# A change to a kernel

A Trainium2 kernel in raw Bass. Each change is traced through the code before it is run; then its result is given, and at the end why.

## The inputs

From the reference program:

~~~python
D_MODEL = 1024
BATCH = 1
SEQ = 256
DEPTH = 2
GRID_W = 64
QBLOCK = 128
NORM_EPS = 1e-6
ROPE_THETA = 10000.0
NEG_INF = -1e30
MLA_HEADS = 8
MLA_Q_RANK = 384
MLA_KV_RANK = 256
MLA_NOPE = 64
MLA_ROPE = 32
MLA_V = 64
DIL_PAIRS = ((128, 1), (512, 4), (2048, 16))
DIL_HALF = 64
DIL_SLOTS = 4
DIL_GROUPS = len(DIL_PAIRS)
DIL_HEADS = DIL_SLOTS * DIL_GROUPS
DIL_HEAD_DIM = 64
GQA_HEADS = 16
GQA_KV_HEADS = 4
GQA_HEAD_DIM = 64
FFN_HIDDEN = -(-8 * D_MODEL // (3 * 256)) * 256
IN_A = MLA_Q_RANK + MLA_KV_RANK + MLA_ROPE
IN_B = 3 * DIL_HEADS * DIL_HEAD_DIM
MIX_IN = IN_A + IN_B
MIX_OUT = MLA_HEADS * MLA_V + DIL_SLOTS * DIL_HEAD_DIM
N_EVEN = (DEPTH + 1) // 2
N_ODD = DEPTH // 2
D_FF = 2816
FFN_RES_WEIGHT = 0.5
GM_WIDTH = 512
GM_GROUPS = 4
GM_CHUNK = 128
RET_HEADS = 4
RET_DK = 64
RET_DV = 128
RET_CHUNK = 128
NSA_HEADS = 8
NSA_KV = 2
NSA_REP = NSA_HEADS // NSA_KV
NSA_DH = 64
CMP_LEN = 32
CMP_STRIDE = 16
CMP_HIDDEN = 128
SLC_BLOCK = 64
N_SELECT = 16
WINDOW = 512
def setup_inputs(seed=0):
    out = dict(first_inputs(seed))
    for name, value in second_inputs(seed + 1).items():
        if name != "x":
            out[name + "_2"] = value
    return out
def setup_inputs(seed=0):
    import zlib
    import numpy as np
    out = dict(_drawn_inputs(seed))
    spreads = {}
    factors = {'mla_q_norm': 8.0,
     'mla_kv_norm': 5.252,
     'mix_norm_c': 5.724,
     'gqa_q_norm': 8.0,
     'gqa_k_norm': 8.0}
    for name, (base, spread) in spreads.items():
        noise = np.random.default_rng([zlib.crc32(name.encode()), seed]).standard_normal(out[name].shape)
        drawn = base * np.exp(spread * noise) if base else spread * noise
        out[name] = __import__('jax').numpy.asarray(drawn.astype(out[name].dtype))
    for name, factor in factors.items():
        out[name] = (out[name] * factor).astype(out[name].dtype)
    return out
~~~

## The kernel

This version passes the check below. Parts that the changes do not touch are left out, as marked.

~~~python
from contextlib import ExitStack
import concourse.bass as bass
import numpy as np
from concourse import mybir
F32 = mybir.dt.float32
F32R = mybir.dt.float32r
ALU = mybir.AluOpType
ACT = mybir.ActivationFunctionType
AX_X = mybir.AxisListType.X
P = 128
S = 256
D = 1024
M = S // P
KC = D // P
TILE = 2048
# ... lines 16 to 31 left out
LAYERS = 2
class Plan:
    def __init__(self):
        self.tile, self.step, self.act, self.dve, self.tb = {}, {}, {}, {}, {}
        self.row, self.side, self.end = {}, {}, {}
        self.rows = self.sides = self.ends = 0
        self.tiles = 0
        self.last_step = []
        self.drains = []
        self.copies = []
    def weights(self, name, drains, steps_per_tile=1):
        self.tile[name], self.step[name] = self.tiles, len(self.drains)
        self.more(drains, steps_per_tile)
    def more(self, drains, steps_per_tile=1):
        for i, who in enumerate(drains):
            if i % steps_per_tile == 0:
                self.tiles += 1
                self.last_step.append(len(self.drains))
            self.last_step[-1] = len(self.drains)
            self.drains.append(who)
    def led_by_pair(self, name, drains, more, pairs=1):
        self.row[name], self.side[name] = self.rows, self.sides
# ... lines 54 to 59 stand in the diff
    def ffn(self, name):
        self.led_by_pair(name, "DD", "DD-" * (NF // 2 - 1) + "-")
        self.sums(name)
    def product(self, name, tiles):
        self.weights(name, "-" * tiles)
        self.sums(name)
    def batches(self, name, who):
        self.tb[name] = len(self.copies)
        self.copies += who
# ... lines 69 to 91 left out
PLAN2 = Plan()
PLAN2.batches("n4", "BBBB")
PLAN2.ffn("fa")
PLAN2.batches("n5", "BBBB")
# ... lines 96 to 106 stand in the diff
TILES = PLAN1.tiles + LAYERS * PLAN2.tiles + 1
# ... lines 108 to 113 stand in the diff
def late_copies(name, who):
    return sum(w in (who, "B") for _, w in LATE[:late_no(name) + 1])
class Numbers:
    def __init__(self, l=None):
        self.l = l
        self.plan = PLAN1 if l is None else PLAN2
# ... lines 120 to 125 left out
        self.step0 = base(len(p1.drains), len(p2.drains))
# ... lines 127 to 129 left out
        self.act0 = base(p1.drains.count("A"), p2.drains.count("A"))
        self.dve0 = base(p1.drains.count("D"), p2.drains.count("D"))
        self.tb0 = base(len(p1.copies), len(p2.copies))
# ... lines 133 to 138 left out
        out.step0 = self.step0 + 6 * pairs
# ... lines 140 to 143 left out
        out.tb0 = self.tb0 + len(n)
# ... lines 145 to 147 left out
    def row(self, stage, pair=0):
        return self.row0 + self.plan.row[stage] + pair + 1
    def side(self, stage):
# ... lines 151 to 153 left out
    def slot(self, tile):
        return (self.tile0_slot + tile) % 3
# ... lines 156 to 163 left out
    def drained(self, step, who):
        n = "".join(self.plan.drains)[:max(step, 0)].count(who)
        return (self.act0 if who == "A" else self.dve0) + n
    def copied(self, tb, who):
        other = "D" if who == "A" else "A"
        copies = self.plan.copies
        if tb < 0:
            return (self.tb_act0 if who == "A" else self.tb_dve0) + tb
        return (self.tb_act0 if who == "A" else self.tb_dve0) + sum(c != other for c in copies[:tb])
    def bank(self, tb):
        return 6 + (self.tb0_parity + tb) % 2
    def quarters(self, stage):
        order = ((0, 0), (0, 1), (1, 0), (1, 1))
        tb = self.plan.tb[stage]
        return [(tb + j, m, q, self.bank(tb + q) if m == 0 else 2 + q) for j, (m, q) in enumerate(order)]
AG_DIL, AG_MLA, AG_GQA, AG_NSA = 0, 6, 10, 18
def tables():
# ... lines 181 to 186 left out
    def halves(a):
        return np.swapaxes(a.reshape(M, P, *a.shape[1:]), 0, 1)
# ... lines 189 to 191 left out
    gc, gs = np.stack([cr, cc], 1), np.stack([sr, sc], 1)
    misc = np.concatenate([np.eye(P, dtype=f32), halves(c).reshape(P, -1), halves(s).reshape(P, -1),
# ... lines 194 to 204 left out
    sl = (f32(2.0) ** (f32(-8.0) * np.arange(1, 9, dtype=f32) / f32(8))).astype(f32)
    k = np.arange(2 * P)[None, :] - P
    nsa = np.empty((P, 8, 2 * P), f32)
# ... lines 208 to 217 left out
    ret = np.stack([np.where(i >= j, np.exp(g * np.maximum(i - j, 0)), 0.0) for g in log_gamma], 1).astype(f32)
    block = np.zeros((P, HN), f32)
    for h in range(HN):
        block[h * NCMP:(h + 1) * NCMP, h] = 1.0
# ... lines 222 to 228 stand in the diff
        def gain_no(n):
            return n if type(n) is int and n < 5 else n - 1
        def at(name, off, cols, dt=F32, shape=None):
            t = nc.alloc_sbuf_tensor_at(name, [P, cols], dt, offset=base[0] + off)
            a = t[:, :]
            if shape:
                names = "abcdef"[:len(shape)]
                a = a.rearrange(f"p ({' '.join(names)}) -> p {' '.join(names)}", **dict(zip(names, shape)))
            return a
        K = 1024
        ctx.enter_context(nc.sbuf_tensor("fence", [P, 207 * 256], F32))
        raw = [at(f"raw{i}", 8 * K * i, TILE) for i in range(3)]
        whi = [at(f"whi{i}", 24 * K + 8 * K * i, TILE, F32R) for i in range(3)]
        wlo = [at(f"wlo{i}", 48 * K + 8 * K * i, TILE, F32R) for i in range(3)]
# ... lines 243 to 245 left out
        yh, yl = ysp[:, 0], ysp[:, 1]
# ... lines 247 to 255 left out
        def little(name, cols, shape=None):
# ... lines 257 to 272 left out
        A = 111 * K
# ... lines 274 to 331 left out
        cbias = tab2[:, 3072:3312].rearrange("p (m h n) -> p m h n", m=M, h=HN)
# ... lines 333 to 345 stand in the diff
        rv = at("rv", A + 39 * K, M * 512, shape=(M, 512))
        rg = at("rg", A + 43 * K, M * 512, shape=(M, 512))
# ... lines 348 to 355 stand in the diff
        kvd = at("kvd", A + 87 * K, 4 * S, shape=(2, 2, S))
# ... lines 357 to 359 left out
        aTh = at("aTh", A + 35 * K, 4 * S, F32R, (4, S))
        aTl = at("aTl", A + 39 * K, 4 * S, F32R, (4, S))
        bTh = at("bTh", A + 87 * K, 4 * S, F32R, (4, S))
        bTl = at("bTl", A + 91 * K, 4 * S, F32R, (4, S))
        cTh = at("cTh", A + 79 * K, 4 * S, F32R, (4, S))
        cTl = at("cTl", A + 83 * K, 4 * S, F32R, (4, S))
# ... lines 366 to 374 left out
        pb = [ctx.enter_context(nc.psum_tensor(f"bank{i}", [P, 512], F32))[:, :] for i in range(8)]
        def sem(name):
            return ctx.enter_context(nc.semaphore(name))
# ... lines 378 to 380 left out
        step_done = sem("step_done")
        drain_act = sem("drain_act")
        drain_dve = sem("drain_dve")
        tb_done = sem("tb_done")
        tb_act = sem("tb_act")
        tb_dve = sem("tb_dve")
# ... lines 387 to 396 left out
        lay_in = sem("lay_in")
# ... lines 398 to 400 left out
        row_done = sem("row_done")
# ... lines 402 to 444 left out
        gm_ready = sem("gm_ready")
# ... lines 446 to 451 left out
        yb_ready = sem("yb_ready")
# ... lines 453 to 455 left out
        co_done = sem("co_done")
# ... lines 457 to 464 stand in the diff
        dve_link = [sem("dve_link0"), sem("dve_link1")]
        N1 = Numbers()
        block = ctx.enter_context(nc.Block())
        def rows3(t, kc, w):
            return t[:, 0:kc * w].rearrange("p (k n) -> p k n", k=kc)
        def bank2(i):
            return pb[i].rearrange("p (a n) -> p a n", a=2)
# ... lines 472 to 475 left out
        def mla_groups():
            out = []
            for q in range(2):
                for m in range(M):
                    i = len(out)
                    hs = [4 * q + h for h in range(4)]
                    out.append(dict(
                        q=[mqT[0:DK1, h, m * P:m * P + P] for h in hs], k=[mkT[0:DK1, h, :] for h in hs],
                        v=lambda h, kt, q=q: mkv[:, kt, 4 * q + h, 64:128], nk=S, p=P0[i % 2], pt=PT0[i % 2],
                        scale=DK1 ** -0.5, bias=None, out=cat_a[:, m, 256 * q:256 * q + 256].rearrange("p (h d) -> p h d", h=4)))
            return out
        def dil_groups():
            out = []
            for m in range(M):
                for g in range(DG):
                    i = len(out)
                    at_ = [(slice(64 * (s % 2), 64 * (s % 2) + 64), 2 * g + s // 2) for s in SLOT_HEADS]
                    out.append(dict(
# ... lines 494 to 496 left out
                        scale=1.0, bias=[dbias[:, 4 * g + 2 * j:4 * g + 2 * j + 2, P * (1 - m):P * (3 - m)] for j in range(2)], out=og[:, m, g, :, :],
# ... lines 498 to 512 left out
        def nsa_groups():
            out = []
            for m in range(M):
                for br in range(2):
                    for x_ in range(2):
# ... lines 518 to 520 left out
                        bias = nbias.rearrange("p (b h) k -> p b h k", b=2)[:, :, 2 * x_:2 * x_ + 2, P * (1 - m):2 * P]
# ... lines 522 to 555 left out
        def _(pool):
# ... lines 557 to 569 left out
            def one(a, i):
                return a[bass.ds(i, 1)].rearrange("a p n -> (a p) n")
            def side_tile(B, stage):
                pool.dma_start(side_of(stage)[1], one(side, B.side(stage))).then_inc(side_in, 16)
# ... lines 574 to 609 left out
            for u in range(5):
# ... lines 611 to 625 left out
                pool.tensor_tensor(gr[:, :, c:c + 256].rearrange("p m (g x f) -> p m g x f", g=8, x=2)[:, :, :, 1, :],
                                   gtp[:, 0], gtp[:, 1], ALU.add).then_inc(gr_pool, 1)
# ... lines 628 to 635 left out
            pool.dma_start(gbc5, gains[5]).then_inc(gain5_in, 16)
            pool.dma_start(tab2, second).then_inc(tab2_in, 16)
# ... lines 638 to 640 left out
            for l in range(LAYERS):
                powers[0] = before + POWERS * l
                n = 5 + 3 * l
# ... lines 644 to 651 stand in the diff
                side_tile(B, "win")
# ... lines 653 to 658 stand in the diff
                for j, op in enumerate((ALU.mult, ALU.add)):
                    for m in range(M):
                        c = slice(1024 + 512 * j, 1536 + 512 * j)
                        pool.tensor_tensor(rnorm[:, m, :], rnorm[:, m, :], lng[:, c], op).then_inc(pool_link, 1)
# ... lines 663 to 674 stand in the diff
                side_tile(B, None)
# ... lines 676 to 678 left out
        def _(pe):
            def three(o, a, b, first, last):
                pe.matmul(o, a[1], b[0], start=first, stop=False)
                pe.matmul(o, a[0], b[1], start=False, stop=False)
                return pe.matmul(o, a[0], b[0], start=False, stop=last)
            def tile_split(B, tile):
                n = B.tile_no(tile) + 1
                pe.wait_ge(hi_made, n)
                pe.wait_ge(lo_made, n)
            def bank_free(B, step, first):
                for s, who in ((drain_act, "A"), (drain_dve, "D")):
                    n = B.drained(step if first else step - 1, who)
                    if type(n) is not int or n > 0:
                        pe.wait_ge(s, n)
            def features(B, tile, kc, w, c0, act, o, late=None, chunks=2):
                s = B.slot(tile)
                hi, lo = rows3(whi[s], kc, w), rows3(wlo[s], kc, w)
                for c in range(chunks):
                    for k in range(kc):
                        if late and c == 0 and k == kc // 2:
                            late()
                        cols = slice(c0 + c * P, c0 + c * P + P)
# ... lines 701 to 714 left out
            def copied(B, n):
                for s, who in ((tb_act, "A"), (tb_dve, "D")):
                    pe.wait_ge(s, B.copied(n, who))
# ... lines 718 to 721 left out
            def batch(B, tb, blocks, rows=P, bank=None):
                if bank is None:
                    bank_used(B, tb)
                o = pb[B.bank(tb) if bank is None else bank]
                for i, b in enumerate(blocks):
                    last = pe.transpose(o[0:rows, i * P:i * P + P], b, ident)
                last.then_inc(tb_done, 1)
# ... lines 729 to 731 left out
            def turn(B, stage, n, m, q):
                tb, _, _, bank = B.quarters(stage)[2 * m + q]
# ... lines 734 to 764 left out
            def product_tile(B, stage, t, act, middle=None):
                tile = B.plan.tile[stage] + t
                tile_split(B, tile)
                s = B.slot(tile)
                hi, lo = rows3(whi[s], 2, 1024), rows3(wlo[s], 2, 1024)
                for j in range(4):
                    if j == 2 and middle:
                        middle()
                    m, c = j // 2, slice(512 * (j % 2), 512 * (j % 2) + 512)
                    tok = slice(m * P, m * P + P)
                    for k in range(2):
                        last = three(pb[2 + j], (act[0][:, 2 * t + k, tok], act[1][:, 2 * t + k, tok]), (hi[:, k, c], lo[:, k, c]),
                                     t == 0 and k == 0, False)
                last.then_inc(step_done, 1)
# ... lines 779 to 800 left out
            def dense(B, stage, i, kind, kc=8, w=256, c0=0, n=256, act=(yh, yl), per_tile=1, bank=None, alone=False, late=None, skipped=0, others=False):
                tile, step = B.plan.tile[stage] + i // per_tile - skipped, B.plan.step[stage] + i
                tile_split(B, tile)
                bank_free(B, step, (i == 0 or alone) and not others)
                o = bank2(i % 2 if bank is None else bank)
                if kind == "F":
                    last = features(B, tile, kc, w, c0, act, o, late, n // P)
                else:
                    last = tokens(B, tile, kc, w, c0, n, act, o, late)
                last.then_inc(step_done, 1)
# ... lines 811 to 1045 left out
            def beside(i):
                if i == 1:
                    dense(B, "gqkv", 5, "T", skipped=1)
                    pe.wait_ge(drain_act, B.drained(B.plan.step["gqkv"] + 5, "A"))
                if i == 2:
                    pe.wait_ge(drain_act, B.drained(B.plan.step["gqkv"] + 6, "A"))
                if i in late_heads:
                    late_batch(f"heads{late_heads[i]}", head_blocks(late_heads[i]))
                if i in outs_turned:
                    late_batch(f"outs{outs_turned[i]}", out_blocks(outs_turned[i]))
                if i == 9:
                    out_copied(0)
                    product_tile(B, "gwo", 0, (yh, yl))
# ... lines 1059 to 1069 left out
            def layer(l):
# ... lines 1071 to 1109 left out
                def retention_out(g):
                    if g == 0:
                        pe.wait_ge(ya_ready, l + 1)
                        pe.wait_ge(drain_act, B.drained(plan.step["win"] + 10, "A"))
# ... lines 1114 to 1118 left out
                def gates_T():
                    pe.wait_ge(drain_act, B.drained(plan.step["win"] + 13, "A"))
# ... lines 1121 to 1124 left out
                def compressed_scores():
                    pe.wait_ge(ng_used, l + 1)
                    pe.wait_ge(drain_dve, B.drained(plan.step["win"] + 15, "D"))
# ... lines 1128 to 1134 left out
                for i in range(2, 17):
# ... lines 1136 to 1153 left out
                            retention_scores(i - 8)
# ... lines 1155 to 1163 stand in the diff
                pe.wait_ge(ro_used, l + 1)
                pe.wait_ge(bd_ready, l + 1)
                for m in range(M):
# ... lines 1167 to 1192 stand in the diff
            for q in range(2):
                turn(Numbers(0), "n4", 5, 0, q)
            for l in range(LAYERS):
                layer(l)
        @block.scalar
        def _(act):
            def split(B, tile):
                s = B.slot(tile)
                act.wait_ge(landed[s], B.landed(tile))
                if B.l is not None or tile >= 3:
                    act.wait_ge(step_done, B.step0 + B.last_step(tile - 3) + 1)
                act.activation(whi[s], raw[s], ACT.Copy).then_inc(hi_made, 1)
            def ahead(B, stage, i, per_tile=1):
                if i % per_tile == 0:
                    split(B, B.plan.tile[stage] + i // per_tile + 2)
# ... lines 1208 to 1210 left out
            def stepped(B, stage, i):
                act.wait_ge(step_done, B.step0 + B.plan.step[stage] + i + 1)
            def hi_T(B, tb, dst, n=512, bank=None):
                act.wait_ge(tb_done, B.tb0 + tb + 1)
# ... lines 1215 to 1217 left out
                act.activation(dst, src, ACT.Copy).then_inc(tb_act, 1)
            def plain_T(B, tb, dst, rows_=P):
                if B.plan.copies[tb] == "A":
                    act.wait_ge(tb_done, B.tb0 + tb + 1)
                    act.activation(dst, pb[B.bank(tb)][0:rows_].rearrange("p (a n) -> p a n", a=dst.shape[1]), ACT.Copy).then_inc(tb_act, 1)
# ... lines 1223 to 1233 left out
            def hi_norm(B, stage, m, q):
                tb, _, _, bank = B.quarters(stage)[2 * m + q]
# ... lines 1236 to 1446 left out
            def outs_high(b):
                act.wait_ge(late_done, late_no(f"outs{b}") + 1)
                act.activation(yh[:, 2 * b:2 * b + 2, :], bank2(0), ACT.Copy).then_inc(late_act, 1)
# ... lines 1450 to 1461 left out
            def layer(l):
# ... lines 1463 to 1468 left out
                for i in range(17):
# ... lines 1470 to 1472 left out
                    if WIN_DRAINS[i] == "A":
                        if i in (0, 10, 12):
                            load_table({0: ACT.Gelu_apprx_tanh, 10: ACT.Silu, 12: ACT.Exp}[i])
                        if i in (0, 4, 8, 10):
                            act.wait_ge(row_done, B.row("win", (0, 4, 8, 10).index(i)))
# ... lines 1478 to 1485 left out
                        else:
                            ins = act.activation(ngT[0:24, :], o[0:24, 0, :], ACT.Exp, scale=-1.0)
                        ins.then_inc(drain_act, 1)
# ... lines 1489 to 1491 left out
# ... lines 1492 to 1530 stand in the diff
                if l < LAYERS - 1:
# ... lines 1532 to 1537 left out
        def _(dve):
# ... lines 1539 to 1548 left out
            def split(B, tile):
                s = B.slot(tile)
                dve.wait_ge(hi_made, B.tile_no(tile) + 1)
                dve.tensor_tensor(wlo[s], raw[s], whi[s].bitcast(F32), ALU.subtract).then_inc(lo_made, 1)
# ... lines 1553 to 1559 left out
            def ahead(B, stage, i, per_tile=1):
                if i % per_tile == 0:
                    split(B, B.plan.tile[stage] + i // per_tile + 2)
            def stepped(B, stage, i):
                dve.wait_ge(step_done, B.step0 + B.plan.step[stage] + i + 1)
            def lo_T(B, tb, dst, hi, n=512, bank=None):
                dve.wait_ge(tb_act, B.copied(tb + 1, "A"))
# ... lines 1567 to 1569 left out
                dve.tensor_tensor(dst, src, hi.bitcast(F32), ALU.subtract).then_inc(tb_dve, 1)
            def plain_T(B, tb, dst, rows_=P):
                if B.plan.copies[tb] == "D":
                    dve.wait_ge(tb_done, B.tb0 + tb + 1)
# ... lines 1574 to 1724 left out
                        dve.tensor_scalar(nmx[:, i % 2, :], mxo, -g["scale"], None, ALU.mult).then_inc(mx_ready, 1)
# ... lines 1726 to 1813 left out
            def beside(i):
                if i < 5:
                    split(B, B.plan.tile["uqa"] + i)
                if i == 0:
                    lo_T(B, tb_cq + 2, kvTl, kvTh)
                if i == 5:
                    queries_turned()
                if i == 6:
                    split(B, B.plan.tile["uqa"] + 5)
                if i == 7:
                    head_T(1)
                    head_T(3)
# ... lines 1826 to 1830 left out
            def weights(m):
                big = bigm[:, m, :]
                dve.wait_ge(wexp, m + 1)
                link(dve.tensor_tensor(dend[:, m], dend[:, m], wd[:, m], ALU.mult))
                link(dve.tensor_tensor(big, dend[:, m, 0, :], dend[:, m, 1, :], ALU.add))
                link(dve.tensor_tensor(big, big, dend[:, m, 2, :], ALU.add))
                link(dve.reciprocal(big, big))
                link(dve.tensor_tensor(wd[:, m], wd[:, m], big.unsqueeze(1).broadcast_to([P, DG, 4]), ALU.mult))
# ... lines 1839 to 1909 left out
            def beside(i):
                if i == 1:
                    turn(3)
                    heads_copied(2)
                if i == 2:
                    mean_squares(4)
                if i == 3:
                    turn(4)
                if i in (6, 8):
                    outs_low((i - 6) // 2)
            def outs_low(b):
                dve.wait_ge(late_act, late_copies(f"outs{b}", "A"))
                dve.tensor_tensor(yl[:, 2 * b:2 * b + 2, :], bank2(0), yh[:, 2 * b:2 * b + 2, :].bitcast(F32), ALU.subtract).then_inc(late_dve, 1)
# ... lines 1923 to 1947 left out
            def layer(l):
                B = Numbers(l)
                plan = B.plan
                ffn(B, "fa", 2 + 2 * l, 0.5, 6 + 3 * l, "n4", "n5", beside=lambda: side_split(B, "win"))
                begins(B, "win", "n5")
                ahead(B, "win", 0)
# ... lines 1954 to 1960 stand in the diff
                        dve.tensor_copy(kcs, pb[2][:, 0:NCMP])
                        dve.tensor_copy(bdrow, pb[3][0:120, 0:64]).then_inc(kc_ready, 1)
                    ahead(B, "win", i - 1)
                    o = bank2(i % 2)
                    if WIN_DRAINS[i] == "D":
# ... lines 1966 to 1978 left out
                        ins.then_inc(drain_dve, 1)
                    if i == 3:
                        dve.wait_ge(drain_dve, B.drained(w0 + 4, "D"))
# ... lines 1982 to 1990 left out
                    if i == 4:
                        dve.wait_ge(drain_act, B.drained(w0 + 2, "A"))
# ... lines 1993 to 2054 left out
                for m in range(M):
                    for g in range(2):
                        hs = slice(4 * g, 4 * g + 4)
                        ins = dve.tensor_tensor(cp[m][:, hs, :], pb[2 + g][:, 60 * m:60 * m + 60].rearrange("p (h n) -> p h n", h=4), cbias[:, m, hs, :], ALU.add)
                    link(ins)
                    link(dve.tensor_reduce(cmx[:, m, :], cp[m], AX_X, ALU.max))
# ... lines 2061 to 2072 stand in the diff
                    link(dve.tensor_scalar(cden[:, m, :], cden[:, m, :], 1e-30, None, ALU.max))
# ... lines 2074 to 2079 stand in the diff
                    dve.tensor_tensor(vA[:, m, :].rearrange("p (h d) -> p h d", h=HN), pb[4 + m].rearrange("p (h d) -> p h d", h=HN),
                                      bc(cden[:, m, :], 64), ALU.mult).then_inc(yc_ready, 1)
                dve.wait_ge(yc_ready, 3 * l + 2)
                def gated(g, i, o):
                    link(dve.reciprocal(rec, den[:, i % 4, :]))
                    link(dve.tensor_tensor(rec.rearrange("p (b h) -> p b h", b=2), rec.rearrange("p (b h) -> p b h", b=2), g["gate"], ALU.mult))
# ... lines 2086 to 2126 stand in the diff
            before = powers[0]
            for l in range(LAYERS):
# ... lines 2129 to 2136 left out
def weight_tile(parts, k_rows):
    w = np.concatenate(parts, 1)
    kc = k_rows // P
# ... lines 2140 to 2143 left out
def weight_stream(a):
    tiles, beside = [], []
    def cols(w, starts, n=256):
        for c in starts:
            tiles.append(weight_tile([w[:, c:c + n]], w.shape[0]))
    def rows(w):
        for r in range(0, w.shape[0], 2 * P):
            tiles.append(weight_tile([w[r:r + 2 * P]], 2 * P))
    def halves(parts, second):
        tiles.append(weight_tile([p[:D // 2] for p in parts], D // 2))
        second.append(weight_tile([p[D // 2:] for p in parts], D // 2))
# ... lines 2155 to 2182 left out
    for l in range(LAYERS):
# ... lines 2184 to 2196 left out
        tiles.append(weight_tile([gl], D))
        for j in (0, 2):
# ... lines 2199 to 2207 stand in the diff
    beside.append(np.zeros((P, TILE), np.float32))
    assert len(tiles) == TILES and len(beside) == SIDES
    return np.stack(tiles), np.stack(beside)
def everywhere(v):
    return np.ascontiguousarray(np.broadcast_to(v.reshape(1, -1), (P, v.size)))
def layer_small(a, l):
    ws = a["gm_ws_2"][l].transpose(2, 0, 1).reshape(P, -1)
    bs = a["gm_bs_2"][l].T
# ... lines 2216 to 2223 stand in the diff
    a = {k: np.asarray(v) for k, v in inputs.items()}
    misc, dil, second = tables()
    norms = [a["mix_norm_ab"][0], a["ffn_norm"][0], a["mix_norm_c"][0], a["ffn_norm"][1], a["final_norm"]]
    for l in range(LAYERS):
        norms += [a["ffn1_norm_2"][l], a["mix_norm_2"][l], a["ffn2_norm_2"][l]]
    norms.append(a["final_norm_2"])
    stream, beside = weight_stream(a)
    arrays = {
        "stream": stream, "side": beside,
        "xin": np.ascontiguousarray(a["x"].reshape(M, P, D).transpose(1, 0, 2)),
        "misc": misc, "dilb": dil, "second": second,
        "gains": np.stack([everywhere(g) for g in norms]),
        "mlag": everywhere(np.concatenate([a["mla_q_norm"][0], a["mla_kv_norm"][0], a["gqa_q_norm"][0], a["gqa_k_norm"][0]])),
# ... lines 2237 to 2246 stand in the diff
~~~

## The check

Each version is built for the chip and then run in the instruction-level simulator with its race detector on. The run must end, and the outputs must be finite and agree with the reference within bounds. A version can fail by a data race, a semaphore race, a deadlock, NaN or inf, wrong values, a read of memory that it has not written, or a refusal by the build. The simulator fills memory that was never written with NaN and refuses most reads of bytes that still belong to an earlier tile.

## Change 1, to the kernel above

~~~diff
--- before.py
+++ after.py
@@ -54,6 +54,10 @@
         self.rows, self.sides = self.rows + pairs, self.sides + 1
         self.weights(name, drains, 2)
         self.more(more)
+    def pairs(self, name, drains):
+        self.row[name] = self.rows
+        self.rows += len(drains) // 2
+        self.weights(name, drains)
     def sums(self, name):
         self.end[name] = self.ends
         self.ends += 1
@@ -96,11 +100,12 @@
 WIN_DRAINS = "AADDAADDAAAAADDDD"
 PLAN2.led_by_pair("win", WIN_DRAINS[:2], WIN_DRAINS[2:], 4)
 PLAN2.batches("cmp", "AA")
-PLAN2.weights("gates", "A" * 12)
+PLAN2.pairs("gates", "D" * 12)
 PLAN2.batches("ya", "BB")
 PLAN2.batches("nsa", "ADADADADADAD")
 PLAN2.batches("y", "BBBB")
 PLAN2.weights("branch", "D" * 12, 2)
+PLAN2.batches("mix", "BBBB")
 PLAN2.product("wo", 4)
 PLAN2.batches("n6", "BBBB")
 PLAN2.ffn("fb")
@@ -108,6 +113,7 @@
 SIDES = PLAN1.sides + LAYERS * PLAN2.sides + 1
 assert PLAN2.tiles % 3 == 0 and len(PLAN2.copies) % 2 == 0
 GATE_BANKS = (1, 0, 1) + (0,) * 9
+BRANCH_BANKS = (2, 3, 0, 1)
 LATE = (("cat2", "B"), ("cat0", "B"), ("heads2", "D"), ("heads3", "A"), ("heads4", "D"), ("outs0", "B"), ("outs1", "B"), ("outs2", "B"))
 def late_no(name):
     return [n for n, _ in LATE].index(name)
@@ -222,7 +228,7 @@
     tril_t = np.triu(np.ones((P, P), f32))
     second = np.concatenate([nsa.reshape(P, -1), ret.reshape(P, -1), cb, block, tril_t], 1)
     return misc, dil.reshape(P, -1), second
-def build(nc, stream, side, xin, misc, dilb, second, gains, mlag, small, rows, out):
+def build(nc, stream, side, xin, misc, dilb, second, gains, mlag, small, rows, gate_rows, out):
     ctx = ExitStack()
     with ctx:
         base = [16896]
@@ -333,13 +339,11 @@
         blockm = tab2[:, 3312:3320]
         trilT = tab2[:, 3320:3448]
         lng = at("lng", A + 14 * K, 2048)
-        hmb = at("hmb", A + 22 * K, 24)
         gbc5 = at("gbc5", A + 14 * K, D)
         gmws = at("gmws", A + 24 * K, 512, shape=(4, P))
         bd = at("bd", A + 24 * K, 512, shape=(HN, 64))
-        sm2 = at("sm2", A + 26 * K, 4 + 128 + 32 + 24)
+        sm2 = at("sm2", A + 26 * K, 4 + 128 + 32)
         gmbs, cw2, cpos = sm2[:, 0:4], sm2[:, 4:132].rearrange("p (i d) -> p i d", i=2), sm2[:, 132:164].rearrange("p (i l) -> p i l", i=2)
-        mb = sm2[:, 164:188]
         uA = at("uA", A + 27 * K, M * 512, shape=(M, 512))
         vA = at("vA", A + 31 * K, M * 512, shape=(M, 512))
         rqk = at("rqk", A + 35 * K, 4 * S, shape=(4, S))
@@ -348,8 +352,9 @@
         nq = at("nq", A + 47 * K, 4 * S, shape=(4, S))
         nk = at("nk", A + 51 * K, 2 * S, shape=(2, S))
         nv = at("nv", A + 53 * K, M * S, shape=(M, S))
-        gates = at("gates", A + 55 * K, 24 * S, shape=(24, S))
-        mix = at("mix", 80 * K, KC * S, shape=(KC, S))
+        gates = at("gates", A + 55 * K, M * 3 * D, shape=(M, 3 * D))
+        gbias = [at(f"gbias{i}", A + o * K, D) for i, o in ((0, 14), (1, 18), (2, 27))]
+        mix = at("mix", 80 * K, M * D, shape=(M, D))
         cw1 = at("cw1", A + 55 * K, 2 * TILE, shape=(2, 16, P))
         P2 = [at(f"p2_{i}", A + 79 * K + 4 * K * i, 1024, shape=(4, S)) for i in range(2)]
         PT2 = [at(f"pt2_{i}", A + 87 * K + 4 * K * i, 1024, shape=(4, M, P)) for i in range(2)]
@@ -457,8 +462,8 @@
         yc_ready = sem("yc_ready")
         mix_pool = sem("mix_pool")
         mix_sum = sem("mix_sum")
-        mixh_made = sem("mixh_made")
-        mix_ready = sem("mix_ready")
+        gb_in = sem("gb_in")
+        gates_made = sem("gates_made")
         pool_link = sem("pool_link")
         layer_done = sem("layer_done")
         out_done = sem("out_done")
@@ -644,8 +649,8 @@
                 pool.wait_ge(layer_done, l + 1)
                 pool.dma_start(lng, one(rows, l)).then_inc(lay_in, 16)
                 pool.dma_start(gmws.rearrange("p g t -> p (g t)"), one(small, l)[:, 0:512]).then_inc(lay_in, 16)
-                pool.dma_start(sm2, one(small, l)[:, 512:700]).then_inc(lay_in, 16)
-                pool.dma_start(cw1.rearrange("p i l c -> p (i l c)"), one(small, l)[:, 700:4796]).then_inc(lay_in, 16)
+                pool.dma_start(sm2, one(small, l)[:, 512:676]).then_inc(lay_in, 16)
+                pool.dma_start(cw1.rearrange("p i l c -> p (i l c)"), one(small, l)[:, 676:4772]).then_inc(lay_in, 16)
                 next_gain(n + 1)
                 B = Numbers(l)
                 pair_over(B, "fa")
@@ -653,6 +658,8 @@
                 halves_power()
                 next_gain(n + 2)
                 power(2)
+                pool.wait_ge(gm_ready, l + 1)
+                pool.dma_start(gbias[0], gate_rows[l, 0]).then_inc(gb_in, 16)
                 power(8)
                 pool.wait_ge(lay_in, 64 * (l + 1))
                 pool.wait_ge(ro_used, l + 1)
@@ -663,12 +670,18 @@
                     pool.wait_ge(pool_link, 4 * l + 2 * j + 2)
                 pool.wait_ge(drain_act, B.drained(B.plan.step["win"] + 12, "A"))
                 pool.tensor_tensor(rg, rg, rnorm, ALU.mult).then_inc(yb_ready, 1)
-                pool.wait_ge(step_done, B.step0 + B.plan.step["branch"] + 4)
-                side_tile(B, "fb")
+                pool.wait_ge(yb_ready, l + 1)
+                pool.dma_start(gbias[1], gate_rows[l, 1]).then_inc(gb_in, 16)
+                pool.wait_ge(tb_done, B.tb0 + B.plan.tb["ya"] + 2)
+                pool.dma_start(gbias[2], gate_rows[l, 2]).then_inc(gb_in, 16)
                 for j in range(4):
-                    pool.wait_ge(drain_dve, B.drained(B.plan.step["branch"] + 4 + j + 1, "D"))
-                    c = slice(2 * j, 2 * j + 2)
-                    pool.tensor_tensor(mix[:, c, :], mix[:, c, :], gates[:, 8 + 2 * j:10 + 2 * j, :], ALU.add).then_inc(mix_pool, 1)
+                    c, m = j // 2, j % 2
+                    if j == 2:
+                        pool.wait_ge(step_done, B.step0 + B.plan.step["branch"] + 8)
+                        side_tile(B, "fb")
+                    pool.wait_ge(drain_dve, B.drained(B.plan.step["branch"] + 2 * (3 * c + 1) + m + 1, "D"))
+                    mc = mix[:, m, 512 * c:512 * c + 512]
+                    pool.tensor_tensor(mc, mc, gates[:, m, 512 * (3 * c + 1):512 * (3 * c + 2)], ALU.add).then_inc(mix_pool, 1)
                 halves_power()
                 next_gain(n + 3)
                 pair_over(B, "fb")
@@ -1155,9 +1168,23 @@
                     if i == 14:
                         gates_T()
                 compressed_scores()
+                def gate_half(h, own=False):
+                    p, m = divmod(h, 2)
+                    bank_free(B, plan.step["gates"] + h, not own)
+                    t = slice(m * P, m * P + P)
+                    for k in range(KC):
+                        tile = plan.tile["gates"] + 2 * p + k // 4
+                        if m == 0 and k % 4 == 0:
+                            tile_split(B, tile)
+                        s, c = B.slot(tile), slice(512 * (k % 4), 512 * (k % 4) + 512)
+                        last = three(pb[GATE_BANKS[h]], (yh[:, k, t], yl[:, k, t]), (whi[s][:, c], wlo[s][:, c]), k == 0, k == KC - 1)
+                        if m == 1 and k % 4 == 3:
+                            last.then_inc(step_done, 1)
+                    if m == 0:
+                        last.then_inc(row_done, 1)
                 tb = plan.tb["cmp"]
                 for m in range(M):
-                    dense(B, "gates", m, "F", bank=GATE_BANKS[m], others=True)
+                    gate_half(m, True)
                     pe.wait_ge(ce_ready, M * l + m + 1)
                     batch(B, tb + m, [P2[0][:, m, 0:120]], 120)
                 square(B, plan.tb["ya"], lambda m, k: uA[:, m, k * P:k * P + P], 4, 8)
@@ -1167,26 +1194,46 @@
                     copied(B, tb + m + 1)
                     pe.matmul(pb[4 + m], PT2[0][0:120, m, 0, :], bd[0:120, :, :].rearrange("p h d -> p (h d)"), start=True, stop=True).then_inc(co_done, 1)
                 def gate_step(i):
-                    dense(B, "gates", 2 + i, "F", bank=GATE_BANKS[2 + i], alone=True, others=i < 2)
+                    gate_half(2 + i, i < 2)
                     if i == 0:
                         pe.wait_ge(yc_ready, 3 * l + 2)
                 attention(B, "nsa", nsa_groups(), AG_NSA + 8 * l, gate_step)
                 tb = plan.tb["y"]
                 pe.wait_ge(yb_ready, l + 1)
                 square(B, tb, lambda m, k: rg[:, m, k * P:k * P + P], 4, 8)
-                for i in range(12):
-                    if i == 1:
+                def branch_half(h):
+                    tile, m = plan.tile["branch"] + h // 2, h % 2
+                    if m == 0:
+                        tile_split(B, tile)
+                    pe.wait_ge(drain_dve, B.drained(plan.step["branch"] + max(h - 3, 0), "D"))
+                    s, t = B.slot(tile), slice(m * P, m * P + P)
+                    act_h, act_l = ((aTh, aTl), (bTh, bTl), (cTh, cTl))[h // 2 % 3]
+                    for k in range(4):
+                        c = slice(512 * k, 512 * k + 512)
+                        last = three(pb[BRANCH_BANKS[h % 4]], (act_h[:, k, t], act_l[:, k, t]), (whi[s][:, c], wlo[s][:, c]), k == 0, k == 3)
+                    last.then_inc(step_done, 1)
+                tb_mix = plan.tb["mix"]
+                def mix_T(j):
+                    c, m = j // 2, j % 2
+                    pe.wait_ge(mix_sum, 4 * l + j + 1)
+                    batch(B, tb_mix + j, [mix[:, m, 512 * c + k * P:512 * c + k * P + P] for k in range(4)])
+                for h in range(12):
+                    if h == 1:
                         pe.wait_ge(yc_ready, 3 * l + 3)
                         square(B, tb + 2, lambda m, k: vA[:, m, k * P:k * P + P], 4, 8)
-                    if i in (4, 8):
-                        copied(B, tb + i // 2)
-                    dense(B, "branch", i, "F", kc=4, w=512, c0=256 * (i % 2), per_tile=2,
-                          act=((aTh, aTl), (bTh, bTl), (cTh, cTl))[i // 4])
+                    if h in (2, 4):
+                        copied(B, tb + h)
+                    if h == 7:
+                        mix_T(0)
+                        mix_T(1)
+                    branch_half(h)
+                mix_T(2)
+                copied(B, tb_mix + 2)
+                product_tile(B, "wo", 0, (yh, yl))
+                mix_T(3)
+                product_tile(B, "wo", 1, (yh, yl))
                 def mixed(t):
-                    pe.wait_ge(mix_ready, 4 * l + t + 1)
-                for t in range(2):
-                    mixed(t)
-                    product_tile(B, "wo", t, (yh, yl))
+                    copied(B, tb_mix + 4)
                 product_end(B, "wo", 4, (yh, yl), mixed, "n6", 7 + 3 * l)
                 ffn(B, "fb", 3 + 2 * l, "n6", 7 + 3 * l, (B.following(), "n4", 8 + 3 * l) if l < LAYERS - 1 else None)
             keep_warm(24, 0)
@@ -1492,39 +1539,42 @@
                 for m in range(M):
                     act.wait_ge(cs_ready, M * l + m + 1)
                     act.activation(P2[0][:, m, 0:120], P2[0][:, m, 0:120], ACT.Exp).then_inc(ce_ready, 1)
-                    if m == 0:
-                        ahead(B, "gates", 0)
-                def gate_drain(i):
-                    stepped(B, "gates", i)
-                    for c in range(2):
-                        j = 2 * i + c
-                        ins = act.activation(gates[:, j, :], bank2(GATE_BANKS[i])[:, c, :], ACT.Tanh, bias=hmb[:, j:j + 1], scale=0.5)
-                    ins.then_inc(drain_act, 1)
-                gate_drain(0)
+                ahead(B, "gates", 0)
+                def gate_tanh(h):
+                    p, m = divmod(h, 2)
+                    act.wait_ge(drain_dve, B.drained(plan.step["gates"] + h + 1, "D"))
+                    g = gates[:, m, 512 * p:512 * p + 512]
+                    act.activation(g, g, ACT.Tanh, scale=0.5).then_inc(gates_made, 1)
+                def compressed_T(m):
+                    tb = plan.tb["cmp"] + m
+                    act.wait_ge(tb_done, B.tb0 + tb + 1)
+                    act.activation(PT2[0][0:120, m, 0, :], pb[B.bank(tb)][0:120, 0:P], ACT.Copy).then_inc(tb_act, 1)
+                gate_tanh(0)
+                compressed_T(0)
                 ahead(B, "gates", 1)
-                tb = plan.tb["cmp"]
-                for m in range(M):
-                    if m:
-                        gate_drain(1)
-                    act.wait_ge(tb_done, B.tb0 + tb + m + 1)
-                    act.activation(PT2[0][0:120, m, 0, :], pb[B.bank(tb + m)][0:120, 0:P], ACT.Copy).then_inc(tb_act, 1)
+                compressed_T(1)
                 square_T(B, plan.tb["ya"], 2, aTh)
+                gate_tanh(1)
                 act.wait_ge(co_done, M * l + 2)
                 attention(B, "nsa", nsa_groups(), AG_NSA + 8 * l,
-                          lambda i: ahead(B, "gates", 2 + i), lambda i: gate_drain(2 + i))
+                          lambda i: ahead(B, "gates", 2 + i), lambda i: gate_tanh(2 + i))
                 ahead(B, "gates", 11)
-                gate_drain(11)
+                gate_tanh(11)
                 def mix_high(j):
-                    act.wait_ge(mix_sum, 4 * l + j + 1)
-                    act.activation(yh[:, 2 * j:2 * j + 2, :], mix[:, 2 * j:2 * j + 2, :], ACT.Copy, scale=0.5).then_inc(mixh_made, 1)
+                    tb, c, m = plan.tb["mix"] + j, j // 2, j % 2
+                    act.wait_ge(tb_done, B.tb0 + tb + 1)
+                    act.activation(yh[:, 4 * c:4 * c + 4, m * P:m * P + P], pb[B.bank(tb)].rearrange("p (a n) -> p a n", a=4), ACT.Copy,
+                                   scale=0.5).then_inc(tb_act, 1)
                 tb = plan.tb["y"]
                 square_T(B, tb, 2, bTh)
-                for i in range(12):
-                    ahead(B, "branch", i, 2)
-                    if i == 0:
+                for h in range(0, 12, 2):
+                    ahead(B, "branch", h, 2)
+                    if h == 0:
                         square_T(B, tb + 2, 2, cTh)
-                    if i >= 9:
-                        mix_high(i - 9)
+                    if h == 6:
+                        mix_high(0)
+                        mix_high(1)
+                mix_high(2)
                 mix_high(3)
                 product(B, "wo", 4, 7 + 3 * l, "n6", "fb")
                 ffn(B, "fb", 3 + 2 * l, "n6", lambda: side_split(B, None))
@@ -1954,7 +2004,6 @@
                 dve.wait_ge(lay_in, 64 * (l + 1))
                 dve.wait_ge(tab2_in, 16)
                 w0 = plan.step["win"]
-                dve.tensor_scalar(hmb, mb, 0.5, None, ALU.mult)
                 for i in range(2, 17):
                     if i == 9:
                         dve.wait_ge(kc_done, l + 1)
@@ -2061,12 +2110,21 @@
                     link(dve.tensor_scalar(cmx[:, m, :], cmx[:, m, :], -1e29, None, ALU.max))
                     ins = dve.tensor_tensor(cp[m], cp[m], bc(cmx[:, m, :], NCMP), ALU.subtract)
                     ins.then_inc(cs_ready, 1)
-                    if m == 0:
-                        ahead(B, "gates", 0)
                 dve.wait_ge(kc_ready, l + 1)
                 dve.tensor_tensor(bd[0:120], bdrow.unsqueeze(1).broadcast_to([120, HN, 64]), bc(blockm[0:120, :], 64), ALU.mult).then_inc(bd_ready, 1)
                 dve.wait_ge(cs_ready, M * (l + 1))
-                ahead(B, "gates", 1)
+                def gate_sum(h):
+                    p, m = divmod(h, 2)
+                    if m == 0:
+                        dve.wait_ge(row_done, B.row("gates", p))
+                    else:
+                        stepped(B, "gates", h)
+                    if h % 4 == 0:
+                        dve.wait_ge(gb_in, 16 * (3 * l + h // 4 + 1))
+                    dve.tensor_tensor(gates[:, m, 512 * p:512 * p + 512], pb[GATE_BANKS[h]],
+                                      gbias[p // 2][:, 512 * (p % 2):512 * (p % 2) + 512], ALU.add).then_inc(drain_dve, 1)
+                gate_sum(0)
+                ahead(B, "gates", 0)
                 for m in range(M):
                     dve.wait_ge(ce_ready, M * l + m + 1)
                     link(dve.tensor_reduce(cden[:, m, :], cp[m], AX_X, ALU.add))
@@ -2074,6 +2132,8 @@
                     link(dve.reciprocal(cden[:, m, :], cden[:, m, :]))
                     link(dve.tensor_tensor(cden[:, m, :].rearrange("p (g r) -> p g r", g=2), cden[:, m, :].rearrange("p (g r) -> p g r", g=2),
                                            ng[:, m, :, :, 0], ALU.mult))
+                gate_sum(1)
+                ahead(B, "gates", 1)
                 square_T(B, plan.tb["ya"], 2, aTl, aTh)
                 for m in range(M):
                     dve.wait_ge(co_done, M * l + m + 1)
@@ -2086,41 +2146,42 @@
                     link(dve.tensor_tensor(og2, o, bc(rec, 64), ALU.mult))
                     link(dve.tensor_tensor(g["out"], g["out"], og2.rearrange("p (b h) d -> p b h d", b=2), ALU.add))
                     dve.sem_inc(o_ready, 1)
-                attention(B, "nsa", nsa_groups(), AG_NSA + 8 * l, gated,
-                          lambda i: ahead(B, "gates", 2 + i))
+                def beside(i):
+                    ahead(B, "gates", 2 + i)
+                    gate_sum(2 + i)
+                attention(B, "nsa", nsa_groups(), AG_NSA + 8 * l, gated, beside)
                 dve.sem_inc(yc_ready, 1)
                 tb = plan.tb["y"]
                 square_T(B, tb, 2, bTl, bTh)
                 b0 = plan.step["branch"]
                 def mix_low(j):
-                    dve.wait_ge(mixh_made, 4 * l + j + 1)
-                    c = slice(2 * j, 2 * j + 2)
-                    dve.scalar_tensor_tensor(out=yl[:, c, :], in0=mix[:, c, :], scalar=0.5, in1=yh[:, c, :].bitcast(F32),
-                                             op0=ALU.mult, op1=ALU.subtract).then_inc(mix_ready, 1)
-                for i in range(12):
-                    if i < 10:
-                        ahead(B, "branch", i, 2)
-                    if i == 0:
+                    tb, c, m = plan.tb["mix"] + j, j // 2, j % 2
+                    dve.wait_ge(tb_act, B.copied(tb + 1, "A"))
+                    sl = (slice(None), slice(4 * c, 4 * c + 4), slice(m * P, m * P + P))
+                    dve.scalar_tensor_tensor(out=yl[sl], in0=pb[B.bank(tb)].rearrange("p (a n) -> p a n", a=4), scalar=0.5, in1=yh[sl].bitcast(F32),
+                                             op0=ALU.mult, op1=ALU.subtract).then_inc(tb_dve, 1)
+                for h in range(12):
+                    t, m = divmod(h, 2)
+                    c, i = divmod(t, 3)
+                    if h < 10:
+                        ahead(B, "branch", h, 2)
+                    if h == 0:
                         square_T(B, tb + 2, 2, cTl, cTh)
-                    if i == 11:
-                        mix_low(2)
-                    stepped(B, "branch", i)
-                    if i == 0:
-                        dve.wait_ge(drain_act, B.drained(plan.step["gates"] + 12, "A"))
-                    j = i % 4
-                    c, gs = slice(2 * j, 2 * j + 2), gates[:, 2 * i:2 * i + 2, :]
-                    if i < 4:
-                        dve.scalar_tensor_tensor(out=mix[:, c, :], in0=gs, scalar=1.0, in1=bank2(i % 2), op0=ALU.add, op1=ALU.mult).then_inc(drain_dve, 1)
-                    else:
-                        dve.scalar_tensor_tensor(out=gs, in0=gs, scalar=1.0, in1=bank2(i % 2), op0=ALU.add, op1=ALU.mult).then_inc(drain_dve, 1)
-                        if i >= 8:
-                            if i in (9, 10):
-                                mix_low(i - 9)
-                            dve.wait_ge(drain_dve, B.drained(b0 + i + 1, "D"))
-                            dve.wait_ge(mix_pool, 4 * l + j + 1)
-                            dve.tensor_tensor(mix[:, c, :], mix[:, c, :], gs, ALU.add).then_inc(mix_sum, 1)
+                        dve.wait_ge(gates_made, 12 * (l + 1))
+                    if h == 7:
+                        mix_low(0)
+                        mix_low(1)
+                    stepped(B, "branch", h)
+                    mc, gs = mix[:, m, 512 * c:512 * c + 512], gates[:, m, 512 * t:512 * t + 512]
+                    dve.scalar_tensor_tensor(out=gs if i else mc, in0=gs, scalar=1.0, in1=pb[BRANCH_BANKS[h % 4]],
+                                             op0=ALU.add, op1=ALU.mult).then_inc(drain_dve, 1)
+                    if i == 2:
+                        dve.wait_ge(drain_dve, B.drained(b0 + h + 1, "D"))
+                        dve.wait_ge(mix_pool, 4 * l + 2 * c + m + 1)
+                        dve.tensor_tensor(mc, mc, gs, ALU.add).then_inc(mix_sum, 1)
+                mix_low(2)
+                ahead(B, "branch", 10, 2)
                 mix_low(3)
-                ahead(B, "branch", 10, 2)
                 dve.sem_inc(layer_done, 1)
                 product(B, "wo", 4, 7 + 3 * l, "n6", "fb")
                 ffn(B, "fb", 3 + 2 * l, 0.5, 8 + 3 * l, "n6", "n4" if l < LAYERS - 1 else None, following=B.following(), beside=lambda: side_split(B, None))
@@ -2199,9 +2260,12 @@
             tiles.append(weight_tile([part(2560 + 64 * h) for h in (j, j + 4, j + 1, j + 5)], D))
         tiles.append(weight_tile([part(3328, P), part(3584, P)], D))
         tiles.append(weight_tile([part(3456, P), part(3712, P)], D))
-        cols(a["w_merge_gate_2"][l], range(0, 3 * D, 256))
-        for i in range(3):
-            cols(a["w_branch_out_2"][l, i], (0, 512), 512)
+        for c in range(0, D, 512):
+            for i in range(3):
+                halves([a["w_merge_gate_2"][l][:, D * i + c:D * i + c + 512]], tiles)
+        for c in range(0, D, 512):
+            for i in range(3):
+                cols(a["w_branch_out_2"][l, i], (c,), 512)
         rows(a["w_o_2"][l])
         ffn(a["ffn2_w1_2"][l], a["ffn2_w2_2"][l])
     tiles.append(np.zeros((P, TILE), np.float32))
@@ -2216,8 +2280,10 @@
     w2 = a["cmp_w2_2"][l].transpose(1, 0, 2).reshape(P, -1)
     pos = a["cmp_pos_2"][l].reshape(2, 16, P).transpose(2, 0, 1).reshape(P, -1)
     w1 = a["cmp_w1_2"][l].reshape(2, 16, P, P).transpose(2, 0, 1, 3).reshape(P, -1)
-    mb = a["b_merge_gate_2"][l].reshape(24, P).T
-    return np.concatenate([ws, bs, w2, pos, mb, w1], 1)
+    return np.concatenate([ws, bs, w2, pos, w1], 1)
+def gate_bias(a, l):
+    b = a["b_merge_gate_2"][l].reshape(3, 2, 512).transpose(1, 0, 2).reshape(3, D)
+    return np.stack([everywhere(r) for r in b])
 def kernel(**inputs):
     import concourse.bacc as _bacc
     from concourse.bass_utils import run_bass_kernel_spmd as _run
@@ -2237,10 +2303,11 @@
         "small": np.stack([layer_small(a, l) for l in range(LAYERS)]),
         "rows": np.stack([everywhere(np.concatenate([a[k][l] for k in ("gm_ln_g_2", "gm_ln_b_2", "ret_gn_g_2", "ret_gn_b_2")]))
                           for l in range(LAYERS)]),
+        "gate_rows": np.stack([gate_bias(a, l) for l in range(LAYERS)]),
     }
     nc = _bacc.Bacc("TRN2", target_bir_lowering=False, num_devices=1)
     d = {k: nc.dram_tensor(k, v.shape, F32, kind="ExternalInput").ap() for k, v in arrays.items()}
     out = nc.dram_tensor("out", (P, M, D), F32, kind="ExternalOutput").ap()
-    build(nc, d["stream"], d["side"], d["xin"], d["misc"], d["dilb"], d["second"], d["gains"], d["mlag"], d["small"], d["rows"], out)
+    build(nc, d["stream"], d["side"], d["xin"], d["misc"], d["dilb"], d["second"], d["gains"], d["mlag"], d["small"], d["rows"], d["gate_rows"], out)
     r = _run(nc, [arrays], core_ids=[0])
     return np.ascontiguousarray(r.results[0]["out"].transpose(1, 0, 2).reshape(1, S, D))
~~~

### Trace

1. Hunks in order.
- Plan gains `pairs`: 12 steps, 12 tiles, 6 `row_done` values.
- PLAN2 `gates` becomes "D"*12, and `mix` "BBBB" is added to the copies.
- `BRANCH_BANKS` is (2, 3, 0, 1); `build` takes `gate_rows`.
- `hmb` and `mb` go; `gates` and `mix` become token-major; `gbias` appears at A+14K, A+18K and A+27K.
- Semaphores `gb_in` and `gates_made` replace `mixh_made` and `mix_ready`.
- Pool: new `small` offsets, three bias DMAs, reordered mix adds.
- PE: `gate_half`, `branch_half`, `mix_T`, and early `wo` tiles.
- ACT: `gate_tanh`, `compressed_T`, `mix_high` from PSUM.
- DVE: `gate_sum`, new branch loop, `mix_low` from PSUM.
- Host: gate and branch tile order, `gate_bias`, new array.

2. Plan counts. `weights(name, drains)` still makes 12 gate tiles, so `PLAN2.tiles % 3` is unchanged. Copies grow by 4, so parity stays even. `row` for gates follows the 4 win rows and precedes `fb`, the order in which PE reaches them. Closed.

3. Gate steps. For p=0, h=0 multiplies all 8 chunks from tiles 0 and 1 and increments `row_done`. h=1 increments `step_done` at k=3 and k=7, so tile 0's last step is gates+0 and tile 1's is gates+1. `gate_sum(0)` waits on the row, `gate_sum(1)` on `stepped(1)`. For p=5, tiles 10 and 11 end at steps 10 and 11. The counts agree.

4. Gate banks. h=0 uses bank 1 with `not own` False: drains through win 15, bank 1's last user. h=1 in bank 0 waits through win 16. h=2 in bank 1 waits through gates 0; h=3 in bank 0 through gates 1; h=4 onward through h-1. Each covers the previous gate reader.

5. Is there a cycle at the start? ACT does both exps, `ahead(0)`, then `gate_tanh(0)`, which needs `gate_sum(0)`, which needs the first row and the first bias. PE reaches `gate_half(1)` after `ce_ready` for m=0, given before `gate_tanh(0)`. ACT's `ahead(1)` needs step gates+0, made in `gate_half(1)`. No cycle. In attention, `ahead(2+i)` at i=1 wants gates+2, made by `gate_half(3)` in the same PE callback, one callback later than before. The callback positions in `attention` are left out, so only a risk remains.

6. Bias storage. `gbias[0]` covers `lng` columns 0 to 1023, gated by `gm_ready`, whose producer is left out. `gbias[1]` covers columns 1024 to 2047; Pool's own reads at `c = slice(1024 + 512 * j, ...)` precede `yb_ready`, which Pool waits for. `gbias[2]` covers exactly `uA`, 4 KiB, after both `ya` batches finish. `gates` is 24 KiB at A+55K over `cw1`, whose matmuls precede the gate row on PE, where matmuls complete in order.

7. Bias completion. Pool issues `pool.dma_start(gbias[0], gate_rows[l, 0]).then_inc(gb_in, 16)`, goes on through `power(8)`, `lay_in`, `ro_used` and the retention norm, then issues `gbias[1]` with the same `gb_in`. DVE waits `gb_in >= 16 * (3 * l + h // 4 + 1)`: 16 at h=0, 32 at h=4, 48 at h=8 for l=0. Does anything hold the second DMA until the first has landed? Pool waits `yb_ready`, which comes from its own multiply, gated by `drain_act` of win 12; none of those printed waits includes `gb_in`. `gate_sum(0)` is not upstream of `yb_ready` either: it runs after all win steps. So both DMAs can be in flight while DVE waits for 16.

8. Does issuing both from Pool rescue it? The Trainium skill's DMA page says a DMA's 16 increments come from engines that finish independently, and that two in-flight DMAs sharing one semaphore let a partial mix meet a wait. For SWDGE all 16 engines post +1. Thus 15 increments of the first and 1 of the second meet 16 while part of `gbias[0]` is still landing. Queue order is no substitute for the completion semaphore.

9. The other pairs. `gbias[2]` is issued after `tb_done` of `ya`; those batches reuse the banks of `cmp`, and `compressed_T(0)` follows `gate_tanh(0)`, so it comes after the wait for 16. It does not come after the wait for 32, which sits at h=4. So `gbias[1]` and `gbias[2]` can overlap too, and 32 can be met by a mix. Waiting for 48 is sound within the layer. By contrast `lay_in` is waited for only at its total of 64 per layer, and the stream has `landed[s]` per slot.

10. Branch. h=0..3 use banks 2, 3, 0, 1; `drained(b + max(h-3, 0))` at h=4 covers h=0, and at h=11 covers h=7. The earlier nsa use of banks 2 and 3 lies in unprinted attention code. Tile order c, i matches t=3c+i, and `h // 2 % 3` picks a, b, c twice. `aTh` is last read at h=7, which agrees with `side_tile` moving to branch+8.

11. Mix. Pool j=0 waits through h=2, j=2 through h=8; DVE adds at h=4, 5, 10, 11 after `mix_pool` 1 to 4. `mix_T(0)` and `mix_T(1)` before h=7 need sums made at h=4 and 5, so no cycle. `mix_high` writes `yh` after all gate matmuls; `mix_low` waits for `tb_act`. It has one PSUM input and one SBUF input, legal on VectorE.

12. Output product. `product_tile` writes banks 2 to 5 after `mix_T(2)` waits for the sum of h=10; by then DVE has issued h=8 and 9, and their results precede `drain_dve` b+11. Both early `wo` tiles are split: tile 0 by `ahead` at 8, tile 1 at 10. `copied(tb_mix + 2)` covers chunks 0 to 3 for both token halves. Closed.

13. Values. 512+4+128+32 = 676, plus 4096 is 4772. `gate_bias` orders 512-blocks as 3c+i, so `gbias[p // 2]` half p % 2 fits. Adding b and then tanh with scale 0.5 replaces the old halved bias.

14. Ranking: the bias semaphore comes first. DVE's wait for 16 can be met by increments of two DMAs that nothing printed orders, and the wait for 32 repeats it. The data race on `gbias` follows from the same cause. The attention callback order and `gm_ready` remain unseen. The forecast is a semaphore race on `gb_in`, with doubt over whether the detector credits the common Pool queue.

Verdict before the run: it fails with a semaphore race (chance of passing: 34 in 100).

### Result

The version failed with a semaphore race.

~~~text
SemaphoreRace: DVE (I-12293) waits for semaphore $185 gb_in >= 16, which can be met by Pool (I-414) (incremented it to 16) and also by Pool (I-428) (incremented it to 32): on hardware the wait may pass after either.
~~~

## Trying a fix

Steps 7 and 8 found it: DVE's wait `gb_in >= 16` can be met by Pool I-414, `gbias[0]`, or I-428, `gbias[1]`. Step 9 finds the twin at 32. Each later transfer must be issued after the earlier one's full count; Pool waits supply that without more semaphores.

~~~diff
--- before.py
+++ after.py
@@ -672,6 +672,8 @@
                 pool.tensor_tensor(rg, rg, rnorm, ALU.mult).then_inc(yb_ready, 1)
                 pool.wait_ge(yb_ready, l + 1)
+                pool.wait_ge(gb_in, 16 * (3 * l + 1))
                 pool.dma_start(gbias[1], gate_rows[l, 1]).then_inc(gb_in, 16)
                 pool.wait_ge(tb_done, B.tb0 + B.plan.tb["ya"] + 2)
+                pool.wait_ge(gb_in, 16 * (3 * l + 2))
                 pool.dma_start(gbias[2], gate_rows[l, 2]).then_inc(gb_in, 16)
                 for j in range(4):
~~~

With the waits, increments to 32 and 48 follow the increments that DVE counted at 16 and 32. The next layer's first transfer follows `layer_done`, which DVE raises after its wait for 48. The new waits depend only on transfers already issued, so they add no cycle. The remaining risk is a hidden second fault: the attention callback order, or the left-out producer of `gm_ready` that guards `lng`. Chance of passing: 77 in 100.

The patched version passed the check.

The run confirms that the two Pool waits remove the reported race and uncover no second fault in the simulator; the patched version was not run on a chip. The patch cures the fault: each later bias transfer is issued after the earlier one's full count. It gives up the overlap of the three transfers, and holds Pool's later work behind the first two. The second wait was not tested alone. The order between the layers rests in part on left-out lines: layer 0 already waits for `layer_done` at 1, and the increment that meets that wait is not printed.

## Why change 1 failed

The deciding rule is on the Trainium skill's DMA page: up to 16 engines each add 1 and finish independently, so with two transfers in flight on a shared semaphore a partial count does not tell which transfer has landed. Before the change the merge bias arrived inside `sm2`, on `lay_in`, which the printed lines wait for only at its total of 64 per layer. By the skill page a chip could read a stale bias too; no chip run is given.

The trace in hindsight. The forecast was right, and steps 7 and 8 decided it.

One detail in step 7 is off by one: `B.drained(B.plan.step["win"] + 12, "A")` counts the drains before step 12, so Pool's wait ends with win 11, not win 12; the conclusion stands.

Step 9's overlap of `gbias[1]` and `gbias[2]` is not in the message, and the order it draws from "those batches reuse the banks of `cmp`" leans on the left-out `bank_used`. The patched version orders that pair anyway.

Steps 5 and 6 left the attention callbacks and the producer of `gm_ready` open; the patched version keeps both unchanged and passes. The doubt in step 14 is settled: the common Pool queue earned no credit.

To carry over. When a change puts several DMAs on one semaphore with a partial wait for each, check that each DMA is issued only after the previous one's full count was waited for; otherwise give each DMA in flight its own semaphore, or wait only for the total.
